# A change to a kernel

A Trainium2 kernel in raw Bass. Each change is traced through the code before it is run; then its result is given, and at the end why.

## The inputs

From the reference program:

~~~python
D_MODEL = 1024
BATCH = 1
SEQ = 256
DEPTH = 2
N_MIXERS = 2
N_HEADS = 8
HEAD_DIM = D_MODEL // N_HEADS
DIFF_HALF = HEAD_DIM // 2
MOBA_BLOCK = 256
MOBA_TOPK = 3
Q_BLOCK = 128
D_FF = -(-8 * D_MODEL // (3 * 256)) * 256
N_BUCKETS = 32
MAX_EXACT = N_BUCKETS // 2
MAX_DISTANCE = 2048
N_MOBA_LAYERS = (DEPTH + 1) // 2
N_DIFF_LAYERS = DEPTH // 2
RMS_EPS = 1e-6
NEG_INF = -1e30
DEPTH_2 = 1
D_MIX = D_MODEL
D_POOL = D_MIX // 2
D_LRU = D_MIX - D_POOL
POOL_WINDOWS = (2, 4, 8, 16)
N_POOL_GROUPS = len(POOL_WINDOWS)
POOL_GROUP_WIDTH = D_POOL // N_POOL_GROUPS
LRU_HEADS = 8
LRU_BLOCK = D_LRU // LRU_HEADS
CONV_WIDTH = 4
LRU_C = 8.0
D_FF_2 = 4 * D_MODEL
PLE_DIM = 256
D_IN_PROJ = D_POOL + D_LRU + D_LRU
_drawn_inputs = setup_inputs
def setup_inputs(seed=0):
    out = dict(first_inputs(seed))
    for name, value in second_inputs(seed + 1).items():
        if name != "x":
            out[name + "_2"] = value
    return out
def setup_inputs(seed=0):
    import zlib
    import numpy as np
    out = dict(_drawn_inputs(seed))
    spreads = {}
    factors = {'pool_b_2': 8.0,
     'pool_scale_2': 3.873,
     'conv_b_2': 8.0,
     'gate_a_b_2': 64.0,
     'gate_x_b_2': 64.0,
     'norm_ple_g_2': 36.693,
     'b_ple_gate_2': 200.0}
    for name, (base, spread) in spreads.items():
        noise = np.random.default_rng([zlib.crc32(name.encode()), seed]).standard_normal(out[name].shape)
        drawn = base * np.exp(spread * noise) if base else spread * noise
        out[name] = __import__('jax').numpy.asarray(drawn.astype(out[name].dtype))
    for name, factor in factors.items():
        out[name] = (out[name] * factor).astype(out[name].dtype)
    return out
~~~

## The kernel

This version passes the check below. Parts that the changes do not touch are left out, as marked.

~~~python
import math
from contextlib import ExitStack
import numpy as np
import concourse.bass as bass
from concourse import mybir
F32 = mybir.dt.float32
F32R = mybir.dt.float32r
BF16 = mybir.dt.bfloat16
ACT = mybir.ActivationFunctionType
ALU = mybir.AluOpType
AX_X = mybir.AxisListType.X
P = 128
D = 1024
KT = D // P
S = 256
ST = S // P
HALF_D = D // 2
DEPTH = 2
HEADS = 8
HD = D // HEADS
HALF = HD // 2
# ... lines 22 to 34 left out
LRU_BLOCK = 64
# ... lines 36 to 41 left out
PAIRS = HEADS // 2
# ... lines 43 to 45 left out
ATTN = [l * PER_LAYER for l in range(DEPTH)]
OPROJ = [a + 3 * PAIRS for a in ATTN]
FFN = [o + KT // 2 for o in OPROJ]
# ... lines 49 to 52 left out
PLE_GATE = PLE_PROJ + 1
N_SLABS = PLE_GATE + 4
# ... lines 55 to 61 stand in the diff
FF_FIRST = [acc[0:2] for acc in OP_ACC]
FF_GATE = [2, 0]
# ... lines 64 to 69 left out
TURN = [[4, 5, 6, 7], [2, 3, 5, 6], [0, 1, 2, 3], [0, 3, 5, 6], [0, 1, 4, 5], [1, 2, 4, 5], [4, 5, 6, 7]]
# ... lines 71 to 79 left out
N_LATE = 6
LRUC_STEPS = 17
# ... lines 82 to 88 stand in the diff
FIRST_MODS = 8
TURN_CHUNKS = (3, 5, 8)
# ... lines 91 to 96 stand in the diff
        return 3 + m - FIRST_MODS
    if m < ADA_GA + 2:
        return FFN[0] + 3 * ((m - ADA_LATER) // 2 + 1) + 2 + m % 2
    a, f = ATTN[1], FFN[1]
    return (a, a + 2, a + 7, a + 9, a + 11, a + 12, f + 2, f + 5, f + 9, f + 12)[m - ADA_GA - 2]
def ada_turn(m):
    return sum(ADA[i][3] == ADA[m][3] for i in range(FIRST_MODS, m + 1))
def ada_last(m):
    return max(i for i in range(m) if ADA[i][3] == ADA[m][3])
LAST = [(0, 0, 512, 0), (1, 0, 512, 1), (0, 512, 1024, 2), (1, 512, 768, 3), (1, 768, 1024, 4)]
# ... lines 107 to 113 left out
WIDE = 32
class Slab:
# ... lines 116 to 126 left out
    def place(self):
        return self.first % RING
    @property
    def bank(self):
# ... lines 131 to 149 left out
def build(nc, x, c, rel_bias, ada_w, ada_b, norm_g, moba_w_qkv, moba_w_o, diff_w_qkv, diff_w_o, diff_lambda,
# ... lines 151 to 153 left out
    V, A, T, G = nc.vector, nc.scalar, nc.tensor, nc.gpsimd
    ds = bass.ds
    LINE = 3 * P
    line_dram = nc.dram_tensor("bias_line", (HEADS, LINE), F32, kind="Internal").ap()
    with ExitStack() as ctx:
        def sb(name, shape, dt=F32):
            return ctx.enter_context(nc.sbuf_tensor(name, shape, dt))
        def sem(name):
            return ctx.enter_context(nc.semaphore(name))
# ... lines 163 to 166 left out
        ada_sum = sb("ada_sum", [P, 3, D])
# ... lines 168 to 172 left out
        o_hi = sb("o_hi", [P, KT, S], F32R)
        o_lo = sb("o_lo", [P, KT, S], F32R)
        silu_g = sb("silu_g", [P, 2, S])
        hid = sb("hid", [P, 2, S])
        hid_hi = sb("hid_hi", [P, 2, S], F32R)
        hid_lo = sb("hid_lo", [P, 2, S], F32R)
# ... lines 179 to 181 left out
        pt = sb("pt", [P, 2, LINE])
        tabA = sb("tabA", [P, P])
# ... lines 184 to 193 stand in the diff
        ssy = sb("ssy", [P, 4, ST, 2])
        vary = sb("vary", [P, 4, ST])
# ... lines 196 to 204 left out
        maxes = sb("maxes", [P, 2, 4])
        sums = sb("sums", [P, 2, 4])
# ... lines 207 to 213 stand in the diff
        subln = sb("subln", [P, 1])
        rel_rows = sb("rel_rows", [N_BUCKETS, HEADS])
# ... lines 216 to 220 left out
        junk = [t[:].rearrange("p a b -> p (a b)") for t in (silu_g, hid)]
        rowsA, rowsB = (hid[:].rearrange("p a b -> p (a b)")[:, n * P:(n + 1) * P] for n in range(2))
# ... lines 223 to 234 stand in the diff
        small_w = qkv[:].rearrange("p a b c -> p (a b c)").rearrange("p (g t d) -> p g t d", g=3, t=CT)
        p_in = pt[:, :, 0:PLE]
# ... lines 237 to 241 left out
        mult = gate_r
# ... lines 243 to 255 left out
        ps = ctx.enter_context(nc.psum_tensor("ps", [P, 8, 512], F32))
        def half(c):
            return slice(c * HALF_D, (c + 1) * HALF_D)
        def tokens(t):
            return slice(t * P, (t + 1) * P)
        def turned_tile(t, c):
            return yg[:, t, half(c)].rearrange("p (f s) -> p f s", f=4)
        def turned_to(z, t, f):
            bank, at = (TURN[z][f // 2], f % 2) if 0 < z < 4 else (TURN[z][2 * t + f // 4], f % 4)
            return ps[:, bank, at * P:(at + 1) * P]
# ... lines 266 to 269 left out
        slab_hi, slab_lo, slab_done = sem("slab_hi"), sem("slab_lo"), sem("slab_done")
        front_hi, front_lo = sem("front_hi"), sem("front_lo")
        first_mods = [[sem(f"first_mods_{i}_{k}") for k in range(2)] for i in range(FIRST_MODS)]
        ada_loaded = [sem(f"ada_loaded_{i}") for i in range(ADA_RING)]
# ... lines 274 to 286 stand in the diff
        acc_done = sem("acc_done")
# ... lines 288 to 326 left out
        def first_mod_place(m):
            if 3 <= m < 6:
                return raw[:, m - 3].rearrange("p (k n) -> p k n", k=2)
            if m == 7:
                return bias[:].rearrange("p a b -> p (a b)").rearrange("p (k n) -> p k n", k=2)
            return ada_place(ADA[m][3])
        def wait_acc(engine, a, t, c, slab):
            if t == 1 and c == 1:
                engine.wait_ge(slab_done, slab + 1)
# ... lines 336 to 339 left out
        def rows(w, j):
            return w.rearrange("(j k p) n -> p j k n", p=P, k=2)[:, ds(j, 1)].rearrange("p j k n -> p (j k) n")
# ... lines 342 to 348 left out
        def on_all(v, at):
            return bass.AP(v.tensor, at, [[0, P], [1, D]])
        block = ctx.enter_context(nc.Block())
        @block.sync
        def _(sp):
            def load_ada(m):
                l, g, kp, place, _ = ADA[m]
                if m == FIRST_MODS:
                    sp.wait_ge(direct_done, 2)
                elif m == FIRST_MODS + 2:
                    sp.wait_ge(h_ready, 4)
# ... lines 360 to 366 stand in the diff
                        load_ada(m)
            def load(n, src, parts):
                if n.first >= RAW:
                    sp.wait_ge(front_lo, n.plus(1 - RAW))
                else:
                    sp.wait_ge(ada_acc, summed(n.first + 4))
                    if n.first + 3 == BY_TENSOR[0][0]:
                        sp.wait_ge(direct_done, 1)
                to = parts(raw[:, n.raw_place])
                k = to.shape[1] // 2
                sp.dma_start(to[:, 0:k], src[:, 0:k]).then_inc(front_loaded[n.raw_place], 16)
                if n.first >= RAW:
                    sp.wait_ge(slab_lo, n.plus(1 - RAW))
                sp.dma_start(to[:, k:2 * k], src[:, k:2 * k]).then_inc(slab_loaded[n.raw_place], 16)
                load_later(n)
            def load_two(n, w, h, second, first=0):
                for ks, free, loaded in ((slice(0, 2), front_lo, front_loaded), (slice(2, 4), slab_lo, slab_loaded)):
                    sp.wait_ge(free, n.plus(1 - RAW))
                    for g in range(2):
                        cs = slice(first + g * second, first + g * second + 256)
                        src = w.rearrange("(h k p) n -> p h k n", p=P, k=4)[:, h, ks, cs]
# ... lines 388 to 390 left out
            sp.dma_start(rowsA[0:ROW_C, :], ada_b.rearrange("l (t p) -> (l t) p", p=P)).then_inc(rowsA_loaded, 16)
            sp.dma_start(rowsA[ROW_C:ROW_C + KT, :], row_tiles(c[0])).then_inc(rowsA_loaded, 16)
            sp.dma_start(rowsA[ROW_SUBLN:ROWS_A, :], diff_subln_g).then_inc(rowsA_loaded, 16)
            sp.dma_start(rel_rows[:], rel_bias).then_inc(rel_loaded, 16)
# ... lines 395 to 417 left out
            for r, n, src in vectors:
                sp.dma_start(rowsB[r:r + n, :], src).then_inc(rows_loaded, 16)
            first_mod(6)
            first_mod(7)
            for l in range(DEPTH):
                for j in range(PAIRS):
                    n = Slab(ATTN[l] + 3 * j)
                    for t in range(3):
                        if l and j == 0 and t < 2:
                            load_two(n + t, w_qkv[l], t, D)
                        else:
                            load(n + t, cols(w_qkv[l], j * 256 + t * D), as_cols)
                for j in range(KT // 2):
                    load(Slab(OPROJ[l] + j), rows(w_o[l], j), as_rows)
                for h in range(2):
                    load_two(Slab(FFN[l] + h), ffn_w_in[l], h, D_FF)
                for j in range(FF_CHUNKS - 1):
# ... lines 435 to 440 left out
                        load(n + 1, cols(ffn_w_in[l], j * 256 + (D_FF + 256)), as_cols)
# ... lines 442 to 448 stand in the diff
                    (small_w[:, 2], pool_w_2[0].rearrange("g c d -> c g d"))]
            for g, w in enumerate((gate_a_w_2, gate_x_w_2)):
                for hh in range(2):
                    at = slice(hh * LRU_BLOCK, (hh + 1) * LRU_BLOCK)
                    late.append((small_w[at, g, :, at], w[0].rearrange("(t h) i j -> h i t j", h=2)[hh]))
            assert len(late) == N_LATE
            for dst, src in late:
                sp.dma_start(dst, src).then_inc(late_loaded, 16)
# ... lines 457 to 473 left out
            sp.wait_ge(mix_ready, 2)
            sp.dma_start(grow[:], on_all(norm_final_g_2, 0)).then_inc(final_row_loaded, 16)
            sp.dma_start(brow, on_all(b_ple_gate_2, 0)).then_inc(brow_loaded, 16)
# ... lines 477 to 489 left out
        def _(pool):
# ... lines 491 to 513 left out
            def load_bias(j):
                src = bass.AP(line_dram.tensor, 2 * j * LINE, [[1, P], [LINE, 2], [1, S]])
# ... lines 516 to 528 left out
        def _(pe):
# ... lines 530 to 533 left out
            def col_slab(n, bank=None, meanwhile=None, z=None):
                pe.wait_ge(front_lo, n.plus(1))
                wh, wl = as_cols(w_hi[:, n.place]), as_cols(w_lo[:, n.place])
                bank = n.bank if bank is None else bank
                if z is not None:
                    for c in range(2):
# ... lines 540 to 542 left out
                        for o in range(2):
                            to, cs = ps[:, bank, o * S:(o + 1) * S], slice(o * P, o * P + P)
                            for k in range(4 * c, 4 * c + 4):
                                T.matmul(to, wh[:, k, cs], h_hi[:, k], start=k == 0 and o == 0, stop=False,
                                         skip_group_check=True)
                                T.matmul(to, wl[:, k, cs], h_hi[:, k], start=False, stop=False, skip_group_check=True)
                        pe.wait_ge(h_ready, 4 * z + 2 * c + 2)
                        for o in range(2):
                            to, cs = ps[:, bank, o * S:(o + 1) * S], slice(o * P, o * P + P)
                            for k in range(4 * c, 4 * c + 4):
                                last = T.matmul(to, wh[:, k, cs], h_lo[:, k], start=False, stop=k == KT - 1,
                                                skip_group_check=True)
# ... lines 555 to 566 left out
            def first_two(n, z, banks, turn_second):
                for t in range(ST):
                    for s in range(2):
                        wh, wl = as_halves(w_hi[:, (n + s).place]), as_halves(w_lo[:, (n + s).place])
                        pe.wait_ge(hi_ready, 4 * z + 2 * t + s + 1)
                        for k in range(4):
# ... lines 573 to 576 left out
                            T.matmul(ps[:, banks[t]], h_hi[:, 4 * s + k, tokens(t)], wl[:, k], start=False, stop=False,
                                     skip_group_check=True)
# ... lines 579 to 600 left out
            def row_part(n, banks, parts, t, c, first, stop):
                hi, lo = parts
# ... lines 603 to 609 left out
            def row_slab(n, banks, parts, first, meanwhile=None):
                for quarter, (t, c) in enumerate(BY_TILE):
                    last = row_part(n, banks, parts, t, c, first, False)
                    if quarter == 3:
                        last.then_inc(slab_done, 1)
                    if meanwhile:
                        meanwhile(quarter)
            def row_last_two(n, banks, parts, parts_next, wait_next, meanwhile=None, at=None):
                for t in range(ST):
                    for c in range(2):
                        last = row_part(n, banks, parts, t, c, False, False)
                        if t == 1 and c == 1:
                            last.then_inc(slab_done, 1)
                        if meanwhile and (t, 0, c) == at:
# ... lines 624 to 626 left out
                    for c in range(2):
                        last = row_part(n + 1, banks, parts_next, t, c, False, True)
                        if (t, c) != (1, 1):
                            last.then_inc(acc_done, 1)
# ... lines 631 to 649 stand in the diff
                    T.matmul(ps[:, MISC], zeros[:, 0:P], zeros[:], start=True, stop=True, skip_group_check=True)
            def turn_scaled(z, t, c):
# ... lines 652 to 655 left out
            def turn_plain(z, t, c):
                for f in range(4):
                    fs = slice((4 * c + f) * P, (4 * c + f + 1) * P)
# ... lines 659 to 686 left out
            pe.wait_ge(c_ready, 1)
            def direct(bank, m, ks, first):
                for k in ks:
                    pe.wait_ge(first_mods[m][k], 16)
                    at = 2 * ADA[m][2] + k
                    for t in range(KT):
                        last = T.matmul(ps[:, bank, t * WIDE:(t + 1) * WIDE], first_mod_place(m)[:, k, t * P:(t + 1) * P],
                                        c_act[:, at:at + 1].to_broadcast([P, WIDE]), start=first and t == 0, stop=False,
                                        skip_group_check=True)
                last.then_inc(direct_done, 1)
            def direct_end(bank, slot):
                for t in range(KT):
                    last = T.matmul(ps[:, bank, t * WIDE:(t + 1) * WIDE], ada_sum[:, slot, t * P:(t + 1) * P], ones[:, 0:WIDE],
                                    start=False, stop=t == KT - 1, skip_group_check=True)
                last.then_inc(ada_reduced, 1)
# ... lines 702 to 708 stand in the diff
            pe.wait_ge(rows_loaded, 16 * N_VECTORS)
            T.transpose(ps[:, 2, 0:P], rowsB, ident[:]).then_inc(tab_turned, 1)
# ... lines 711 to 713 left out
            pe.wait_ge(ada_acc, summed(8))
            direct_end(1, 1)
            keep_warm(10)
            pe.wait_ge(mod_ready, 2)
            pe.wait_ge(tab_ready, 2)
            for l in range(DEPTH):
# ... lines 720 to 728 left out
                def attend(pairs):
# ... lines 730 to 734 left out
                    for hh in range(2):
# ... lines 736 to 741 left out
                        else:
                            early, late = (ps[:, MISC, hh * S + t * P:hh * S + (t + 1) * P] for t in range(ST))
                            T.matmul(early, pt[:, hh, 0:P], v[:, 0, hs], start=True, stop=True, skip_group_check=True)
                            T.matmul(late, pt[:, hh, P:2 * P], v[:, 0, hs], start=True, stop=False,
                                     skip_group_check=True)
                            last = T.matmul(late, pt[:, hh, 2 * P:3 * P], v[:, 1, hs], start=False, stop=True,
                                            skip_group_check=True)
# ... lines 749 to 799 left out
                def last_attention(quarter):
                    if quarter == 1:
                        turn_probs(pairs, (5, 6))
                    elif quarter == 2:
# ... lines 804 to 808 left out
                if l:
                    pe.wait_ge(ada_acc, summed(ADA_GF))
                if l == 0:
                    reduce_mods(2, (1, 2))
                else:
                    reduce_mods(0, (SLOT_COLS,))
                pe.wait_ge(o_ready, PAIRS * l + 3)
# ... lines 816 to 830 stand in the diff
                def gate_up(n, chunks):
# ... lines 832 to 834 left out
                def gate_up_tokens(n, chunks):
                    pe.wait_ge(hid_ready, chunks)
                    for s in range(2):
                        wh, wl = as_halves(w_hi[:, (n + s).place]), as_halves(w_lo[:, (n + s).place])
# ... lines 839 to 847 left out
                        last.then_inc(slab_done, 1)
# ... lines 849 to 869 left out
                for chunk in range(2, FF_CHUNKS - 1):
# ... lines 871 to 875 left out
                    if chunk == FF_CHUNKS - 2:
                        pe.wait_ge(mod_ready, 7)
                        pe.wait_ge(hid_lo_ready, base + chunk)
                        spread_row((FF_GATE[l], MISC), 2 * l + 1)
# ... lines 880 to 890 stand in the diff
                chunk = FF_CHUNKS - 1
# ... lines 892 to 963 left out
            def gate_part(n, j, piece):
                t, a, b, bank = piece
                cs, to = slice(a % HALF_D, a % HALF_D + b - a), ps[:, bank, 0:b - a]
# ... lines 967 to 991 left out
        def _(act):
# ... lines 993 to 1015 left out
            def x_square(z, t, c):
# ... lines 1017 to 1020 left out
                if z:
                    left, of = junk[c], xt[:, t, half(c)]
                else:
                    left, of = h_part(h_lo, t, c), xt[:, t, half(c)].rearrange("p (f s) -> p f s", f=4)
                A.activation(left, of, ACT.Square, accum_out=ssx[:, z, t, c:c + 1]).then_inc(xsq_done, 1)
            def x_root(z, t):
                act.wait_ge(x_var, 2 * z + t + 1)
                act.wait_ge(xsq_done, 4 * z + 2 * t + 2)
                A.activation(rmsx[:, z, t:t + 1], ssx[:, z, t, 1:2], ACT.Sqrt, bias=varx[:, z, t:t + 1],
                             scale=1.0 / D).then_inc(x_rms, 1)
            def hi_part(z, unit, t, c):
                act.wait_ge(t_ready, T_BASE[z] + (unit if z else unit // 2) + 1)
                A.activation(h_part(h_hi, t, c), turned_tile(t, c), ACT.Copy).then_inc(hi_ready, 1)
            def t_modulated(z, unit, t, c, gains, shift):
                act.wait_ge(turned, 4 * z + unit + 1)
                for f in range(2 if z else 0, 4):
                    k = 4 * c + f
                    last = A.activation(turned_tile(t, c)[:, f], turned_to(z, t, k), ACT.Identity,
                                        bias=mods[:, shift, k:k + 1], scale=gains[:, k:k + 1])
                last.then_inc(t_act_ready, 1)
            def modulated(z, t, c, gains, shift):
# ... lines 1042 to 1045 left out
                A.activation(h_part(h_hi, t, c), turned_tile(t, c), ACT.Copy).then_inc(hi_ready, 1)
            def own_hi_part(count, t, c):
                act.wait_ge(t_act_ready, count)
# ... lines 1049 to 1061 stand in the diff
                y_root(b, t)
            def x_squares(z, t):
# ... lines 1064 to 1080 left out
            def tokens_out(n, banks, t):
                if t == 0:
                    act.wait_ge(first_done, 2)
                else:
                    act.wait_ge(slab_done, n.plus(2))
                A.activation(junk[t], ps[:, banks[t]], ACT.Copy).then_inc(tok_ready, 1)
# ... lines 1087 to 1093 stand in the diff
                x_square(0, t, c)
            for t in range(ST):
# ... lines 1096 to 1098 left out
            act.wait_ge(mod_ready, 2)
# ... lines 1100 to 1107 left out
            for l in range(DEPTH):
# ... lines 1109 to 1211 left out
                def gated_tile(chunk, n, t):
                    if t == 0:
                        act.wait_ge(tile_done, turned_chunks(l, chunk))
                    else:
                        act.wait_ge(slab_done, n.plus(2))
# ... lines 1217 to 1221 left out
                def hidden_hi(chunk, parts):
                    act.wait_ge(hid_ready, chunk)
                    A.activation(hidden_parts(parts)[0], hid[:], ACT.Copy).then_inc(hid_hi_ready, 1)
# ... lines 1225 to 1230 left out
                A.activation(hidden_parts(0)[0], ps[:, MISC].rearrange("p (o s) -> p o s", o=2), ACT.Copy)\
                    .then_inc(hid_hi_ready, 1)
                for chunk in range(1, FF_CHUNKS):
# ... lines 1234 to 1239 left out
                        gated_tile(chunk, n, 0)
                        gated_tile(chunk, n, 1)
# ... lines 1242 to 1252 stand in the diff
                        turned_hi(chunk, chunk % 2)
                    else:
# ... lines 1255 to 1281 left out
            A.activation(rmsx[:, 4], varx[:, 4], ACT.Sqrt, bias=eps[:, 0:1], scale=1.0 / D).then_inc(x_rms, 1)
# ... lines 1283 to 1411 left out
            A.activation(rmsx[:, 7, 1:2], ss_last[:], ACT.Sqrt, bias=varx[:, 7, 1:2], scale=1.0 / D).then_inc(x_rms, 1)
# ... lines 1413 to 1417 left out
        def _(dve):
            def front(n):
# ... lines 1420 to 1422 left out
                V.tensor_tensor(w_lo[:, n.place, FRONT], raw[:, n.raw_place, FRONT],
                                w_hi[:, n.place, FRONT].bitcast(F32), ALU.subtract).then_inc(front_lo, 1)
            def back(n):
# ... lines 1426 to 1428 left out
                V.tensor_tensor(w_lo[:, n.place, BACK], raw[:, n.raw_place, BACK],
                                w_hi[:, n.place, BACK].bitcast(F32), ALU.subtract).then_inc(slab_lo, 1)
            def split_lo(n):
                front(n)
# ... lines 1433 to 1449 stand in the diff
                        dve.wait_ge(ada_acc, summed(m, k))
                        V.scalar_tensor_tensor(out=ada_sum[:, slot], in0=buffer[:, k], scalar=scalar,
# ... lines 1452 to 1464 stand in the diff
                dve.wait_ge(mod_ready, mods_done)
                V.scalar_tensor_tensor(out=gain[:, i], in0=mods[:, g], scalar=1.0, in1=tabB[:, row:row + KT],
                                       op0=ALU.add, op1=ALU.mult).then_inc(gain_ready, 1)
            def gate_row(b, banks, sums):
                dve.wait_ge(gate_rows_loaded, 32 * (b + 1))
                dve.wait_ge(ada_reduced, sums)
                for c in range(2):
                    V.tensor_tensor(bias_row[:, half(c)], bias_row[:, half(c)], ps[:, banks[c]], ALU.add)\
# ... lines 1473 to 1488 left out
            def x_update(b, t):
                dve.wait_ge(y_rstd, 2 * b + t + 1)
                dve.wait_ge(y_gained, 4 * b + 2 * t + 2)
                for c in range(2):
                    V.scalar_tensor_tensor(out=xt[:, t, half(c)], in0=yg[:, t, half(c)], scalar=rsy[:, b, t:t + 1],
                                           in1=xt[:, t, half(c)], op0=ALU.mult, op1=ALU.add).then_inc(x_ready, 1)
# ... lines 1495 to 1547 left out
            def bank(n):
                return ps[:, n.bank].rearrange("p (o s) -> p o s", o=2)
# ... lines 1550 to 1555 stand in the diff
            V.tensor_copy(rel_t[:], ps[0:HEADS, 1, 0:N_BUCKETS]).then_inc(rel_ready, 1)
# ... lines 1557 to 1562 stand in the diff
            ada(4)
            ada(5)
            dve.wait_ge(ada_reduced, 1)
            mod(SC_A, ps[:, 0, 0:KT * WIDE:WIDE])
# ... lines 1567 to 1573 left out
            dve.wait_ge(ada_reduced, 2)
            mod(SH_A, ps[:, 1, 0:KT * WIDE:WIDE])
            dve.wait_ge(gain_ready, 1)
            dve.wait_ge(mod_ready, 2)
# ... lines 1578 to 1585 left out
            def lambda_sum():
                dve.wait_ge(lam_exp, 1)
                V.tensor_tensor(lam_s[:, 0:1], lam_s[:, 3:4], lam_s[:, 2:3], ALU.subtract).then_inc(lam_step, 1)
                dve.wait_ge(lam_step, 3)
                V.tensor_scalar(neg_lam[:], lam_s[:, 0:1], -LAMBDA_INIT, None, ALU.add).then_inc(lam_step, 1)
# ... lines 1591 to 1612 left out
            for l in range(DEPTH):
# ... lines 1614 to 1728 left out
                n = Slab(OPROJ[l])
# ... lines 1730 to 1734 left out
                heads_low(pairs, slice(6, 8))
                if l == 0:
# ... lines 1737 to 1748 stand in the diff
                base = FF_CHUNKS * l
                def hidden(chunk):
                    at = chunk - base
                    dve.wait_ge(silu_ready, chunk + l + 1 - turned_chunks(l, at - 1))
                    dve.wait_ge(slab_done, n.plus(2))
# ... lines 1754 to 1760 left out
                def hidden_tile(chunk, n, t):
                    dve.wait_ge(tile_silu, 2 * turned_chunks(l, chunk) - 1 + t)
                    if t:
                        dve.wait_ge(slab_done, n.plus(2))
# ... lines 1765 to 1770 left out
                def turned_lo(chunk, parts):
                    hi, lo = hidden_parts(parts)
                    dve.wait_ge(hid_hi_ready, base + chunk + 1)
                    V.tensor_tensor(lo, ps[:, FF_GATE[l]].rearrange("p (o s) -> p o s", o=2), hi.bitcast(F32),
                                    ALU.subtract).then_inc(hid_lo_ready, 1)
                def hidden_lo(chunk, parts):
                    hi, lo = hidden_parts(parts)
# ... lines 1778 to 1787 left out
                V.tensor_tensor(hidden_parts(0)[1], ps[:, MISC].rearrange("p (o s) -> p o s", o=2),
                                hidden_parts(0)[0].bitcast(F32), ALU.subtract).then_inc(hid_lo_ready, 1)
                for chunk in range(1, FF_CHUNKS):
                    n = Slab(FFN[l] + 3 * chunk - 1)
                    last = chunk == FF_CHUNKS - 1
                    m = ADA_LATER + 2 * (chunk - 1)
                    if last:
                        gate_row(2 * l + 1, (FF_GATE[l], MISC), (8, 11)[l])
# ... lines 1796 to 1800 left out
                    elif l and chunk == KT // 2 + 1:
                        decay()
                    if not last:
                        split_lo(n + 4)
                    if chunk == FF_CHUNKS - 2:
# ... lines 1806 to 1814 stand in the diff
                        hidden_tile(chunk, n, 0)
                        hidden_tile(chunk, n, 1)
                    else:
                        hidden(base + chunk + 1)
# ... lines 1819 to 1826 stand in the diff
                        turned_lo(chunk, chunk % 2)
                    elif not last:
# ... lines 1829 to 1835 stand in the diff
                    dve.wait_ge(lam_loaded, 16)
                    V.tensor_tensor(lam_prod[:], lam_in[:, 0:4:2], lam_in[:, 1:4:2], ALU.mult).then_inc(lam_step, 1)
                    V.tensor_scalar(lruc[:, 0], tabB[:, R_L:R_L + CT], -1.0, None, ALU.mult).then_inc(lruc_step, 1)
                    V.tensor_scalar(subln[:], tabA[:, ROW_SUBLN:ROW_SUBLN + 1], 1.0 - LAMBDA_INIT, None, ALU.mult)
                    dve.wait_ge(lam_step, 1)
                    V.tensor_reduce(lam_s[:, 0:2], lam_prod[:], AX_X, ALU.add).then_inc(lam_step, 1)
# ... lines 1842 to 1901 left out
            src = up
            for g in range(len(POOL_WINDOWS)):
# ... lines 1904 to 1907 left out
                src = dst
# ... lines 1909 to 1976 left out
            def squared_lo(chunk, parts):
                hi, lo = hidden_parts(parts)
# ... lines 1979 to 1991 left out
            for chunk in range(2):
                hi, lo = hidden_parts(chunk)
# ... lines 1994 to 2035 left out
            def gate_in(j):
                t, a, b, bank = LAST[j]
# ... lines 2038 to 2105 left out
~~~

## The check

Each version is built for the chip and then run in the instruction-level simulator with its race detector on. The run must end, and the outputs must be finite and agree with the reference within bounds. A version can fail by a data race, a semaphore race, a deadlock, NaN or inf, wrong values, a read of memory that it has not written, or a refusal by the build. The simulator fills memory that was never written with NaN and refuses most reads of bytes that still belong to an earlier tile. The race detector takes semaphore waits and drains, with what follows from them, as order. Queue order serves between TensorE's matmuls and transposes, except in the row-tile case below; on another engine it does not order a compute instruction's write after an earlier compute instruction's read, whatever the distance. It also counts as data races, when nothing orders them, two engines on one PSUM bank and 32-partition quadrant, reads included; two matmuls from different row tiles of one tiling mode into one bank and quadrant; and two Pool instructions in which different Q7 cores both read or both write the same 16 partitions, the cores being counted from each operand's start partition. A wait on an engine's compute instruction covers its earlier compute instructions. Most reads of SBUF or PSUM bytes last written under another tensor's name are refused, padding included.

## Change 1, to the kernel above

~~~diff
--- before.py
+++ after.py
@@ -55,7 +55,9 @@
 SH_A, SC_A, G_A, SH_F, SC_F, G_F = range(6)
 ADA_RING = 3
 FFN_MODS = (SH_A, SC_A, SH_F)
-SLOT_GF, SLOT_COLS, SLOT_GA = 0, 1, 2
+SLOT_GF, SLOT_COLS, SLOT_GA, SLOT_TURN = 0, 1, 2, 4
+HALF_P = P // 2
+PIECES = 4
 MISC = 3
 FF_ACC = [4, 5, 6, 7]
 OP_ACC = [[0, 1, 4, 7], [1, 2, 4, 7]]
@@ -82,7 +84,7 @@
 FIRST_TWO = (SC_A, SH_A)
 ADA = [(0, FIRST_TWO[m // 4], m % 4, (m + 1) % 3, m // 4) for m in range(8)]
 ADA += [(0, G_A + c3, kp, c3, c3) for kp in range(4) for c3 in range(3)]
-ADA += [(l, g, kp, j % 3, SLOT_COLS if l else SLOT_GF) for j, (l, g, kp) in enumerate(
+ADA += [(l, g, kp, j % 3, (SLOT_TURN if g == SC_A else SLOT_COLS) if l else SLOT_GF) for j, (l, g, kp) in enumerate(
     [(l, g, kp) for i, later in enumerate(FFN_MODS)
      for l, g, kp in [(1, later, kp) for kp in range(4)] + [(0, G_F, i)]] + [(0, G_F, 3)])]
 ADA += [(1, g, kp, (kp + 1) % 2, slot) for g, slot in ((G_A, SLOT_GA), (SC_F, SLOT_COLS), (G_F, SLOT_GF)) for kp in range(4)]
@@ -91,6 +93,8 @@
 ADA_LATER, ADA_GA, ADA_SCF, ADA_GF = 20, 36, 40, 44
 BY_TENSOR = ((5, 1), (7, 1))
 def summed(m, k=0):
+    if m > FIRST_MODS:
+        return summed(FIRST_MODS) + PIECES * (m - FIRST_MODS) + k
     return 2 * m + k - sum(block < (m, k) for block in BY_TENSOR)
 def ada_after(m):
     if m < ADA_LATER:
@@ -184,10 +188,12 @@
         tabB = sb("tabB", [P, P])
         ident = sb("ident", [P, P])
         ones = sb("ones", [P, P])
-        ones_r = sb("ones_r", [P, P], F32R)
+        half_ones = sb("half_ones", [P, 2, WIDE])
+        half_ones_r = sb("half_ones_r", [P, 2, P], F32R)
         zeros = sb("zeros", [P, 512], BF16)
         diag = sb("diag", [P, ST, P])
         c_act = sb("c_act", [P, KT])
+        c_half = sb("c_half", [P, KT, 2])
         mods = sb("mods", [P, 12, KT])
         gain = sb("gain", [P, 4, KT])
         rstd = sb("rstd", [P, S])
@@ -207,7 +213,7 @@
         rsums = sb("rsums", [P, 2, 4])
         eps = sb("eps", [P, 1])
         ss_last = sb("ss_last", [P, 1])
-        lam_in = sb("lam_in", [P, 4, HALF])
+        lam_in = diag[:].rearrange("p t (n d) -> p (t n) d", n=2)
         lam_prod = sb("lam_prod", [P, 2, HALF])
         lam_s = sb("lam_s", [P, 4])
         neg_lam = sb("neg_lam", [P, 1])
@@ -223,12 +229,15 @@
         def hidden_parts(chunk):
             at = slice(4 + 2 * (chunk - 1), 6 + 2 * (chunk - 1))
             return (hid_hi[:], hid_lo[:]) if chunk == 0 else (o_hi[:, at], o_lo[:, at])
-        ada_hi, ada_lo = (o[:].rearrange("p a b -> p (a b)")[:, 0:D] for o in (o_hi, o_lo))
-        def gate_split(b, c):
+        ada_hi, ada_lo = (o[:].rearrange("p a b -> p (a b)")[:, 0:HALF_D] for o in (o_hi, o_lo))
+        def gate_split(b):
             if b % 2:
-                return ada_hi[:, c * HALF_D:(c + 1) * HALF_D], ada_lo[:, c * HALF_D:(c + 1) * HALF_D]
-            return [(small, o[:, 6:8])[c].rearrange("p a b -> p (a b)")
-                    for small, o in ((hid_hi[:], o_hi), (hid_lo[:], o_lo))]
+                return ada_hi, ada_lo
+            return [small[:].rearrange("p a b -> p (a b)") for small in (hid_hi, hid_lo)]
+        def sums_of(slot):
+            return ada_sum[:, slot % 3, half(slot // 3)]
+        def by_columns(banked):
+            return banked.rearrange("p (t h w) -> p h t w", t=KT // 2, h=2)[:, :, :, 0]
         GATE_PART = (ADA_LATER - 3, ADA_GA - 1, ADA_SCF - 1, len(ADA) - 1)
         def ada_place(p):
             return ada_raw[:, p] if p < 2 else yg[:]
@@ -274,13 +283,13 @@
         ada_acc, ada_reduced, mod_ready, gain_ready = (
             sem(n) for n in ("ada_acc", "ada_reduced", "mod_ready", "gain_ready"))
         gate_hi_ready, gate_lo_ready = sem("gate_hi_ready"), sem("gate_lo_ready")
-        ada_hi_ready, ada_lo_ready = sem("ada_hi_ready"), sem("ada_lo_ready")
         rows_loaded, x_loaded = sem("rows_loaded"), sem("x_loaded")
         rowsA_loaded = sem("rowsA_loaded")
         gate_rows_loaded, row_step, row_ready = sem("gate_rows_loaded"), sem("row_step"), sem("row_ready")
         final_row_loaded, brow_loaded = sem("final_row_loaded"), sem("brow_loaded")
         ident_step, const_ready, diag_zero = sem("ident_step"), sem("const_ready"), sem("diag_zero")
         tab_turned, tab_ready, c_ready = sem("tab_turned"), sem("tab_ready"), sem("c_ready")
+        half_ready, c_half_ready = sem("half_ready"), sem("c_half_ready")
         rel_turned, rel_ready, line_zero, line_ready, line_stored = (
             sem(n) for n in ("rel_turned", "rel_ready", "line_zero", "line_ready", "line_stored"))
         bias_loaded = [sem(f"bias_loaded_{j}") for j in range(PAIRS)]
@@ -360,7 +369,11 @@
                 elif m == ADA_LATER + 2:
                     sp.wait_ge(h_ready, 8)
                 sp.wait_ge(ada_acc, summed(max(ada_last(m) + 1, min(m - 2, FIRST_MODS))))
-                sp.dma_start(ada_place(place), rows(ada_w[l][:, ds(g * D, D)], kp)).then_inc(ada_loaded[place], 16)
+                to = ada_place(place).rearrange("p k n -> p (k n)").rearrange("p (j n) -> p j n", j=PIECES)
+                for h in range(2):
+                    src = ada_w[l][ds(kp * PIECES * HALF_P, PIECES * HALF_P), ds(g * D + h * HALF_D, HALF_D)]
+                    sp.dma_start(to[h * HALF_P:(h + 1) * HALF_P], src.rearrange("(j p) n -> p j n", p=HALF_P))\
+                        .then_inc(ada_loaded[place], 16)
             def load_later(n):
                 for m in range(FIRST_MODS, len(ADA)):
                     if ada_after(m) == n.first:
@@ -442,7 +455,7 @@
                     load(n + 2, rows(ffn_w_out[l], j), as_rows)
                 load(Slab(FFN[l] + 3 * FF_CHUNKS - 1), rows(ffn_w_out[l], FF_CHUNKS - 1), as_rows)
                 if l == 0:
-                    sp.dma_start(lam_in[:], bass.AP(diff_lambda.tensor, 0, [[0, P], [HALF, 4], [1, HALF]]))\
+                    sp.dma_start(lam_in, bass.AP(diff_lambda.tensor, 0, [[0, P], [HALF, 4], [1, HALF]]))\
                         .then_inc(lam_loaded, 16)
             sp.wait_ge(diag_zero, 1)
             late = [(p_in, p_2[0, 0].rearrange("(t p) d -> p t d", p=P)),
@@ -631,19 +644,26 @@
                         if meanwhile and (t, 1, c) == at:
                             meanwhile()
                 last.then_inc(slab_done, 1)
+            def reduce_first(bank, slot):
+                for t in range(KT):
+                    at = t * WIDE
+                    last = T.matmul(ps[:, bank, at:at + WIDE], ada_sum[:, slot, t * P:(t + 1) * P], ones[:, 0:WIDE],
+                                    start=True, stop=True)
+                last.then_inc(ada_reduced, 1)
+            def reduce_tile(bank, at, slot, t):
+                return T.matmul(ps[:, bank, at + 2 * WIDE * t:at + 2 * WIDE * (t + 1)], sums_of(slot)[:, t * P:(t + 1) * P],
+                                half_ones[:], start=True, stop=True, skip_group_check=True)
             def reduce_mods(bank, slots):
                 for s, slot in enumerate(slots):
-                    for t in range(KT):
-                        at = (s * KT + t) * WIDE
-                        last = T.matmul(ps[:, bank, at:at + WIDE], ada_sum[:, slot, t * P:(t + 1) * P], ones[:, 0:WIDE],
-                                        start=True, stop=True)
+                    for t in range(KT // 2):
+                        last = reduce_tile(bank, s * KT * WIDE, slot, t)
                 last.then_inc(ada_reduced, 1)
             def spread_row(banks, b):
-                pe.wait_ge(gate_lo_ready, 2 * b + 2)
+                pe.wait_ge(gate_lo_ready, b + 1)
+                hi, lo = gate_split(b)
                 for c in range(2):
-                    hi, lo = gate_split(b, c)
-                    T.matmul(ps[:, banks[c]], ones_r[:], hi, start=True, stop=False, skip_group_check=True)
-                    last = T.matmul(ps[:, banks[c]], ones_r[:], lo, start=False, stop=True, skip_group_check=True)
+                    T.matmul(ps[:, banks[c]], half_ones_r[:, c], hi, start=True, stop=False, skip_group_check=True)
+                    last = T.matmul(ps[:, banks[c]], half_ones_r[:, c], lo, start=False, stop=True, skip_group_check=True)
                 last.then_inc(ada_reduced, 1)
             def keep_warm(n):
                 for _ in range(n):
@@ -702,7 +722,8 @@
             pe.wait_ge(ada_acc, summed(2))
             keep_warm(26)
             pe.wait_ge(ada_acc, summed(4))
-            reduce_mods(0, (0,))
+            reduce_first(0, 0)
+            pe.wait_ge(half_ready, 1)
             pe.wait_ge(xs_ready, 4)
             for t, c in BY_HALF:
                 turn_scaled(0, t, c)
@@ -816,15 +837,6 @@
                 row_last_two(n + 2, OP_ACC[l], heads(2), heads(3), lambda: pe.wait_ge(o_ready, PAIRS * l + 4),
                              (lambda: turn_heads(PAIRS)) if l else None, (0, 0, 0))
                 turn_first(2 * l + 1)
-                def reduce_two(quarter):
-                    reduce_tile(2 * quarter)
-                    reduce_tile(2 * quarter + 1)
-                def reduce_tile(t):
-                    ts, to = slice(t * P, (t + 1) * P), ps[:, MISC, 2 * t:2 * t + 2]
-                    T.matmul(to, ada_hi[:, ts], ones_r[:, 0:2], start=True, stop=False, skip_group_check=True)
-                    last = T.matmul(to, ada_lo[:, ts], ones_r[:, 0:2], start=False, stop=True, skip_group_check=True)
-                    if t == KT - 1:
-                        last.then_inc(ada_reduced, 1)
                 def down(n, chunks, parts, meanwhile=None):
                     pe.wait_ge(hid_lo_ready, chunks)
                     row_slab(n, FF_ACC, hidden_parts(parts), chunks == base + 1, meanwhile)
@@ -880,11 +892,13 @@
                     turns = l == 0 and chunk in TURN_CHUNKS
                     if turns:
                         i = TURN_CHUNKS.index(chunk)
-                        pe.wait_ge(ada_lo_ready, i + 1)
+                        pe.wait_ge(ada_acc, summed(ADA_LATER + 5 * i + 4))
                         pe.wait_ge(mod_ready, i + 4)
                     def inside(quarter):
                         if turns:
-                            reduce_two(quarter)
+                            tile = reduce_tile(MISC, 0, ADA[ADA_LATER + 5 * i][4], quarter)
+                            if quarter == 3:
+                                tile.then_inc(ada_reduced, 1)
                         if by_token(l, chunk) and quarter == 1:
                             turn_hid(chunk)
                     down(n + 2, base + chunk, (chunk - 1) % 2, inside)
@@ -1049,13 +1063,9 @@
                 A.activation(h_part(h_hi, t, c), turned_tile(t, c), ACT.Copy).then_inc(hi_ready, 1)
             def gate_hi(b):
                 act.wait_ge(ada_acc, summed(GATE_PART[b] + 1))
-                if b == 1:
-                    act.wait_ge(ada_reduced, 7)
-                elif b == 3:
-                    act.wait_ge(slab_done, OPROJ[1] + KT // 2)
-                for c in range(2):
-                    A.activation(gate_split(b, c)[0], ada_sum[:, ADA[GATE_PART[b]][4], half(c)], ACT.Copy)\
-                        .then_inc(gate_hi_ready, 1)
+                if b % 2:
+                    act.wait_ge(slab_done, OPROJ[b // 2] + KT // 2)
+                A.activation(gate_split(b)[0], sums_of(ADA[GATE_PART[b]][4]), ACT.Copy).then_inc(gate_hi_ready, 1)
             def y_squares(b, a, banks, slab, t):
                 for c in range(2):
                     y_square(b, a, banks, slab, t, c)
@@ -1087,7 +1097,12 @@
             act.wait_ge(tab_ready, 1)
             A.activation(c_act[:], tabA[:, ROW_C:ROW_C + KT], ACT.Silu).then_inc(c_ready, 1)
             act.wait_ge(const_ready, 3)
-            A.activation(ones_r[:], ones[:], ACT.Copy)
+            act.wait_ge(c_ready, 1)
+            for to in range(2):
+                for of in range(2):
+                    last = A.activation(c_half[to * HALF_P:(to + 1) * HALF_P, :, of],
+                                        c_act[of * HALF_P:(of + 1) * HALF_P], ACT.Copy)
+            last.then_inc(c_half_ready, 1)
             A.preload_act_table(ACT.Sqrt)
             act.wait_ge(x_loaded, 16)
             for t, c in BY_TILE:
@@ -1242,11 +1257,6 @@
                     else:
                         gated(n, FF_GATE[l] if chunk == 1 else FF_FREE[l])
                         split_hi(n + 4)
-                    if l == 0 and chunk in TURN_CHUNKS:
-                        i = TURN_CHUNKS.index(chunk)
-                        act.wait_ge(ada_acc, summed(ADA_LATER + 5 * i + 4))
-                        act.wait_ge(ada_reduced, i + 4)
-                        A.activation(ada_hi, ada_sum[:, SLOT_COLS], ACT.Copy).then_inc(ada_hi_ready, 1)
                     if chunk < FF_CHUNKS - 1:
                         split_hi(n + 5)
                     if by_token(l, chunk):
@@ -1433,17 +1443,24 @@
                 back(n)
             def ada(m):
                 _, _, kp, place, slot = ADA[m]
-                if m < FIRST_MODS:
-                    buffer = first_mod_place(m)
-                else:
-                    buffer = ada_place(place)
-                    dve.wait_ge(ada_loaded[place], 16 * ada_turn(m))
+                if m >= FIRST_MODS:
+                    buffer = ada_place(place).rearrange("p k n -> p (k n)").rearrange("p (j n) -> p j n", j=PIECES)
+                    dve.wait_ge(ada_loaded[place], 32 * ada_turn(m))
+                    for j in range(PIECES):
+                        scalar = c_half[:, 2 * kp + j // 2, j % 2:j % 2 + 1]
+                        if kp == 0 and j == 0:
+                            V.tensor_scalar(sums_of(slot), buffer[:, j], scalar, None, ALU.mult).then_inc(ada_acc, 1)
+                        else:
+                            dve.wait_ge(ada_acc, summed(m, j))
+                            V.scalar_tensor_tensor(out=sums_of(slot), in0=buffer[:, j], scalar=scalar,
+                                                   in1=sums_of(slot), op0=ALU.mult, op1=ALU.add).then_inc(ada_acc, 1)
+                    return
+                buffer = first_mod_place(m)
                 for k in range(2):
                     if (m, k) in BY_TENSOR:
                         continue
                     scalar = c_act[:, 2 * kp + k:2 * kp + k + 1]
-                    if m < FIRST_MODS:
-                        dve.wait_ge(first_mods[m][k], 16)
+                    dve.wait_ge(first_mods[m][k], 16)
                     if kp == 0 and k == 0:
                         V.tensor_scalar(ada_sum[:, slot], buffer[:, k], scalar, None, ALU.mult).then_inc(ada_acc, 1)
                     else:
@@ -1452,13 +1469,16 @@
                                                in1=ada_sum[:, slot], op0=ALU.mult, op1=ALU.add)\
                             .then_inc(ada_acc, 1)
             def gate_lo(b):
-                for c in range(2):
-                    hi, lo = gate_split(b, c)
-                    dve.wait_ge(gate_hi_ready, 2 * b + c + 1)
-                    V.tensor_tensor(lo, ada_sum[:, ADA[GATE_PART[b]][4], half(c)], hi.bitcast(F32), ALU.subtract)\
-                        .then_inc(gate_lo_ready, 1)
+                hi, lo = gate_split(b)
+                dve.wait_ge(gate_hi_ready, b + 1)
+                V.tensor_tensor(lo, sums_of(ADA[GATE_PART[b]][4]), hi.bitcast(F32), ALU.subtract)\
+                    .then_inc(gate_lo_ready, 1)
             def mod(g, sums):
                 V.tensor_tensor(mods[:, g], sums, tabA[:, g * KT:(g + 1) * KT], ALU.add).then_inc(mod_ready, 1)
+            def mod_by_halves(g, banked):
+                V.tensor_tensor(mods[:, g].rearrange("p (h t) -> p h t", h=2), by_columns(banked),
+                                tabA[:, g * KT:(g + 1) * KT].rearrange("p (h t) -> p h t", h=2), ALU.add)\
+                    .then_inc(mod_ready, 1)
             def gain_of(i, mods_done):
                 l, k = i // 2, i % 2
                 g, row = 6 * l + (SC_A, SC_F)[k], R_NORM + (4 * l + 2 * k) * KT
@@ -1550,6 +1570,11 @@
             V.memset(ones[:], 1.0).then_inc(const_ready, 1)
             V.memset(zeros[:], 0.0).then_inc(const_ready, 1)
             V.memset(eps[:], EPS).then_inc(const_ready, 1)
+            for h in range(2):
+                for c in range(2):
+                    V.memset(half_ones[h * HALF_P:(h + 1) * HALF_P, c], 1.0 if h == c else 0.0)
+                    last = V.memset(half_ones_r[h * HALF_P:(h + 1) * HALF_P, c], 1.0 if h == c else 0.0)
+            last.then_inc(half_ready, 1)
             dve.wait_ge(tab_turned, 1)
             V.tensor_copy(tabA[:, 0:ROWS_A], ps[:, 0, 0:ROWS_A]).then_inc(tab_ready, 1)
             dve.wait_ge(rel_turned, 1)
@@ -1557,6 +1582,7 @@
             dve.wait_ge(c_ready, 1)
             for m in range(4):
                 ada(m)
+            dve.wait_ge(c_half_ready, 1)
             dve.wait_ge(ident_step, 2)
             for t in range(ST):
                 x_inverse(0, t)
@@ -1737,12 +1763,12 @@
                     split_lo(n + 4)
                 if l == 0:
                     dve.wait_ge(ada_reduced, 4)
-                    mod(SH_F, ps[:, 2, 0:KT * WIDE:WIDE])
-                    mod(SC_F, ps[:, 2, KT * WIDE:2 * KT * WIDE:WIDE])
+                    mod_by_halves(SH_F, ps[:, 2, 0:KT * WIDE])
+                    mod_by_halves(SC_F, ps[:, 2, KT * WIDE:2 * KT * WIDE])
                     gain_of(1, 4)
                 else:
                     dve.wait_ge(ada_reduced, 10)
-                    mod(6 + SC_F, ps[:, 0, 0:KT * WIDE:WIDE])
+                    mod_by_halves(6 + SC_F, ps[:, 0, 0:KT * WIDE])
                     gain_of(3, 8)
                 split_lo(n + 5)
                 post_norm(2 * l, OP_ACC[l], gain[:, 2 * l + 1], 2 + 2 * l, 6 * l + SH_F)
@@ -1806,9 +1832,6 @@
                         gate_lo(2 * l + 1)
                     if l == 0 and chunk in TURN_CHUNKS:
                         i = TURN_CHUNKS.index(chunk)
-                        dve.wait_ge(ada_hi_ready, i + 1)
-                        V.tensor_tensor(ada_lo, ada_sum[:, SLOT_COLS], ada_hi.bitcast(F32), ALU.subtract)\
-                            .then_inc(ada_lo_ready, 1)
                     if last:
                         split_lo(n + 4)
                     if by_token(l, chunk):
@@ -1819,8 +1842,6 @@
                     if last:
                         hidden_lo(base + chunk + 1, chunk % 2)
                     split_lo(n + 5)
-                    if l == 0 and chunk in TURN_CHUNKS:
-                        dve.wait_ge(ada_lo_ready, i + 1)
                     if l == 0 and not last:
                         ada(m + 1)
                     if by_token(l, chunk):
@@ -1829,7 +1850,7 @@
                         hidden_lo(base + chunk + 1, chunk % 2)
                     if l == 0 and chunk in TURN_CHUNKS:
                         dve.wait_ge(ada_reduced, i + 5)
-                        mod(6 + FFN_MODS[i], ps[:, MISC, 0:2 * KT:2])
+                        mod_by_halves(6 + FFN_MODS[i], ps[:, MISC, 0:KT * WIDE])
                         if i == 1:
                             gain_of(2, 6)
                 if l == 0:
~~~

### Trace

1. Hunks in diff order:
 - `SLOT_TURN = 4`, `HALF_P = 64`, `PIECES = 4`. Layer 1 `SC_A` moves to slot 4.
 - `summed` counts 4 per later block.
 - `half_ones`, `half_ones_r` and `c_half` are added. `ones_r` goes. `lam_in` becomes a view of `diag`.
 - `gate_split(b)`, `sums_of` and `by_columns` are rewritten or added.
 - `ada_hi_ready`/`ada_lo_ready` go. `half_ready`/`c_half_ready` come.
 - `load_ada` issues two 64-partition DMAs.
 - PE: `reduce_first`, `reduce_tile`, `reduce_mods`, `spread_row`, and the MISC reduction per quarter.
 - ACT: one `gate_hi` copy, four `c_half` copies, and the `ada_hi` copy is removed.
 - DVE: `ada`, `gate_lo`, `mod_by_halves`, memsets, and the `ada_lo` work is removed.

2. Counts on `ada_acc`. `summed(8)` = 16 - 2 = 14. `summed(8, j)` takes the old branch and gives 14 + j, which is right for four increments. `summed(9)` = 18 and `summed(35)` = 14 + 108 = 122. Block 8 with j = 1 waits for 15, exactly one increment after 14. The last block, 47, begins at 14 + 156 = 170 and ends at 174, and `summed(48)` = 174. The counts agree.

3. Loads. `to` is [128, 4, 512] over 2048 words. Partition h*64+p, piece j, receives `w[kp*256 + j*64 + p, g*D + h*512 + n]`. The scalar is `c_half[:, 2*kp + j//2, j%2]`. Each output half copies `c_act[of*64:...]`, so partition h*64+p holds c at 128*(2kp+j//2) + 64*(j%2) + p, the same row. Middle case kp = 1, j = 3: row 256+192+p; the scalar is tile 3, half 1, 384+64+p = 448+p, equal. Partition starts 0 and 64 are quadrant aligned. `c_half_ready` increments on the fourth copy, and the DVE waits for it before any m >= 8. ACT's own `c_ready` wait orders its read of `c_act`.

4. Does the shared `ada_loaded[place]` allow an early pass? Two DMAs give 32, and the wait is `32 * ada_turn(m)`. The next DMA pair of that place is issued only after `ada_acc` has reached `summed(ada_last(m)+1)`, so no later increment can fill the count. The Trainium skill's DMA page asks for the full 16 of every DMA; 32 is both. Closed.

5. Slots. `sums_of(4)` = `ada_sum[:, 1, 512:1024]`, and slots 0, 1, 2 are the first halves.
 - Blocks 20-23 are `SH_A` in slot 1, 24 is gate slot 0, 25-28 `SC_A` slot 4, 29 slot 0, 30-33 `SH_F` slot 1, 34-35 slot 0.
 - The DVE runs blocks 20+2(chunk-1) and the next one. In chunk 3 these are 24 and 25, while PE reads slot 1. With the removed `ada_lo_ready` wait, would block 25 overwrite what PE reads? It now writes slot 4, disjoint bytes.
 - Chunk 5 has blocks 28 and 29; PE reads slot 4 after `summed(29)` and 29 writes slot 0. Chunk 6 writes slot 1 by block 30, after the DVE's chunk 3 wait `ada_reduced, 5`. In chunk 8 PE reads slot 1 after `summed(34)`, and 34 and 35 write slot 0.
 - Blocks 40-43 take slot 1 after `ada_reduced, 7`.
 - Slot 0 at block 24 follows the readers of gate part 0: `gate_lo` waits for ACT, and `gate_row` waits for the PE reduction that follows `gate_lo_ready`.

6. First slots. Block 8 rewrites slot 0 and block 9 slot 1, both once wide operands of `reduce_first` and `direct_end`. The DVE has `ada_reduced` 1 and then 2 waited for in its early code. The positions of `ada(8)` onward are left out and unaltered by the diff.

7. PE reduction. lhsT is 128 columns of the sums; rhs `half_ones` is [128, 2, 32]; out is 64 columns. Tile t lands at 64t, so t = 3 ends at 256, inside `0:KT * WIDE`. In `reduce_mods(2, (1, 2))` the second slot covers 256-511, exactly the bank. `by_columns` gives [p, h, t], and the mods view is h*4+t, which is feature h*512 + t*128 + p. The fact that each `start=True` clears bits is harmless: nothing accumulates there and the data stay, as the Trainium skill's PSUM page states. In MISC quarters 0..3 write 0, 64, 128, 192, and quarter 3 increments `ada_reduced`; matmuls complete in order. The earlier DVE read of MISC is covered by `mod_ready, i + 4` for i = 1 and 2, and by `hid_lo_ready` for i = 0. The counts 5, 6, 7 still match `i + 5`.

8. `half_ones`: four memsets of 64 partitions each, 1 where h == c. `half_ready` is on the final one and PE waits for it before `turn_scaled`, hence before both consumers. Could F32R memset be refused? The operand is an SBUF write of a 4-byte dtype, with 1.0 and 0.0 exact in any rounding. The Trainium skill does not say that memset of this dtype is barred, so this remains a small build risk.

9. Gate path. `spread_row` uses `half_ones_r[:, c]` [128,128] with hi [128,512], so bank c receives features of half c: right. `gate_hi_ready` and `gate_lo_ready` rise once per b, and the waits are b+1 for both. Odd b uses `o_hi`/`o_lo` tiles 0:2. The replaced wait is `slab_done, OPROJ[b // 2] + KT // 2`, all output-projection slabs, whose PE reads are the last of those tiles; hidden parts use 4:6. DVE's write of `ada_lo` follows `gate_hi_ready`, so it inherits that order. Removing `ada_reduced, 7` loses nothing, since the column reduction no longer touches these buffers. Even b keeps `hid_hi`/`hid_lo`, which were the old c = 0 buffers; their readers and writers around it are partly left out.

10. `lam_in` on `diag`: 2*128 = 256 = 4*64 words, one tensor name, written wholly by the DMA before the DVE's `lam_loaded` wait. Is the DMA after any earlier use of `diag`? SP issues it after FFN slab loads that wait on `front_lo`, raised by the DVE. Any later user of `diag` is in left-out lines, and none is printed.

11. `reduce_first` keeps the old full-width form with `ones`. SBUF falls: +256 +1024 +64 -512 -1024 = -192 bytes. Semaphores are two out, two in. Remaining names: printed lines keep no `ones_r`, `ada_hi_ready` or `ada_lo_ready`.

12. Deadlock: PE waits for `half_ready`, which comes from early DVE memsets behind no PE result. `c_half_ready` needs `c_ready` and `const_ready` only. The chunk 3 DVE wait needs blocks 20-23, done in chunks 1 and 2. No cycle appears.

13. Forecast: no printed access fails. The riskiest new access is PE reading slot 1 while DVE starts block 25 in chunk 3; the line `SLOT_TURN if g == SC_A` closes it. What is left is the F32R memset and unseen uses of `diag`. The version should pass.

Verdict before the run: it passes the check (chance of passing: 80 in 100).

### Result

The version was refused by the build.

~~~text
AssertionError: memset: ap has dtype dt.float32r, which MEMSET cannot write (the compiler back end fails NEFF generation with NCC_IXCG864, an ISA check); memset a float32 bitcast of the access pattern instead, ap.bitcast(dt.float32), which fills it with the constant's float32 bits (a float32r matmul truncates the low 12 mantissa bits of whatever the tile holds)
  line 2125, in kernel: build(nc, *args)
  line 1427, in build: @block.vector
  line 1576, in _: last = V.memset(half_ones_r[h * HALF_P:(h + 1) * HALF_P, c], 1.0 if h == c else 0.0)
~~~

## Trying a fix

Steps 8 and 13 left this open as a build risk. The message's line 1576 is the `V.memset` into `half_ones_r`, declared F32R, and MEMSET cannot write dt.float32r. The repair can write the float32 bits of 1.0 and 0.0 through a float32 view of the same bytes; no other printed memset writes F32R.

~~~diff
--- before.py
+++ after.py
@@ -1574,5 +1574,5 @@
                 for c in range(2):
                     V.memset(half_ones[h * HALF_P:(h + 1) * HALF_P, c], 1.0 if h == c else 0.0)
-                    last = V.memset(half_ones_r[h * HALF_P:(h + 1) * HALF_P, c], 1.0 if h == c else 0.0)
+                    last = V.memset(half_ones_r[h * HALF_P:(h + 1) * HALF_P, c].bitcast(F32), 1.0 if h == c else 0.0)
             last.then_inc(half_ready, 1)
             dve.wait_ge(tab_turned, 1)
~~~

The view has dtype float32 and the same bytes, and 1.0 and 0.0 have zero low mantissa bits, so the float32r matmul reads them exactly. Counts, waits and space stay as they were. The check may still object to float32r operands written by a memset, or show a second fault that the build stop hid: a race on `diag` through `lam_in`, or one in the split buffers `hid_hi` and `hid_lo`, whose other users are partly left out. Chance of passing: 77 in 100.

The patched version passed the check.

The run confirms the cause: the build takes the memset through `.bitcast(F32)`, and the check passes; the patched version was not run on a chip. The patch cures the fault by giving the instruction a dtype that it may write. It adds no wait and gives up no part of the change. The races the forecast feared on `diag`, `hid_hi` and `hid_lo` partly rested on left-out lines, and the run reported none. No other printed place needs mending.

## Why change 1 failed

The rule comes from the build's message: the operand that a MEMSET writes may not have dtype float32r, whatever constant it is given. Before the change, the F32R constant was filled by `A.activation(ones_r[:], ones[:], ACT.Copy)`, a copy from an F32 tensor, so no memset had that dtype. The memset into `half_ones`, one line earlier in the loop, is legal because that tensor is plain `F32`.

On a chip. The build refuses this version, so no program exists and nothing reaches a chip.

The trace in hindsight. Step 8 went wrong. It asked "Could F32R memset be refused?" and answered with the width of the dtype and the exactness of 1.0 and 0.0, then left "a small build risk". Exact values say nothing about whether the instruction may write that dtype. The printed code gave a hint: the removed line filled `ones_r` by an ACT copy from F32, and the printed memsets of the old version, of `ones`, `zeros` and `eps`, all write F32 or BF16. The change brought in a new pairing of instruction and dtype.

Step 11 counts the bytes correctly: 1344 added and 1536 removed give the net of -192. Step 13 rightly names the memset among what is left, but gives first place to an access that step 5 had already closed. Its forecast that no printed access fails, and that the version should pass, was false: the memset into `half_ones_r` is printed, and the build refuses it. The patched version passed with the slots, counts and waits of the change as they were.

To carry over. When a change adds a memset, check the dtype of the operand that it writes. MEMSET may not write float32r, and an exactly representable constant does not make the operand legal; the fill can go through `.bitcast(F32)`.
